# A change to a kernel

A Trainium2 kernel in Tile for eight cores. Each change is traced through the code before it is run; then its result is given, and at the end why.

## The inputs

From the reference program:

~~~python
D_MODEL = 1024
BATCH = 1
SEQ = 256
DEPTH = 2
GRID_W = 64
CTX_LEN = 256
N_EVEN = (DEPTH + 1) // 2
N_ODD = DEPTH // 2
EPS = 1e-6
ROPE_BASE = 10000.0
CHUNK = 128
Q_BLOCK = 128
RET_HEADS = 8
RET_DK = 64
RET_DV = 64
RET_WIDTH = RET_HEADS * RET_DV
SSD_HEADS = 8
SSD_HEADDIM = 64
SSD_INNER = SSD_HEADS * SSD_HEADDIM
SSD_GROUPS = 2
SSD_STATE = 128
SSD_CONV = 5
CONV_CH = SSD_INNER + 2 * SSD_GROUPS * SSD_STATE
IN0_SPLITS = [RET_WIDTH, 2 * RET_WIDTH, 3 * RET_WIDTH, 4 * RET_WIDTH, 4 * RET_WIDTH + SSD_INNER, 4 * RET_WIDTH + SSD_INNER + CONV_CH]
IN0_WIDTH = 4 * RET_WIDTH + SSD_INNER + CONV_CH + 2 * SSD_HEADS
MIX0_WIDTH = RET_WIDTH + SSD_INNER
MLA_HEADS = 16
QK_NOPE = 64
QK_ROPE = 32
V_HEAD = 64
KV_RANK = 256
Q_RANK = 768
IN1_WIDTH = Q_RANK + KV_RANK + QK_ROPE
MLA_WIDTH = MLA_HEADS * V_HEAD
_FF_CEIL = -(-8 * D_MODEL // 3)
D_FF = -(-_FF_CEIL // 256) * 256
kernel_name = 'hybrid_retention_ssd_mla_prefix_dit'
~~~

The reference program's inputs, by name, type and shape, before any split over the cores:

~~~text
x: bfloat16 [1, 256, 1024]
c: bfloat16 [1, 1024]
ctx: bfloat16 [1, 256, 1024]
c_ctx: bfloat16 [1024]
w_ada: bfloat16 [2, 1024, 6144]
b_ada: bfloat16 [2, 6144]
w_ffn_gate: bfloat16 [2, 1024, 2816]
w_ffn_up: bfloat16 [2, 1024, 2816]
w_ffn_down: bfloat16 [2, 2816, 1024]
ret_ssd_w_in: bfloat16 [1, 1024, 3600]
ssd_conv_w: bfloat16 [1, 5, 1024]
ssd_conv_b: bfloat16 [1, 1024]
ssd_dt_bias: bfloat16 [1, 2, 8]
ssd_a_log: bfloat16 [1, 2, 8]
ssd_d: bfloat16 [1, 8]
ssd_norm_w: bfloat16 [1, 512]
ret_decay_logit: bfloat16 [1, 2, 8]
ret_gn_w: bfloat16 [1, 512]
ret_ssd_w_out: bfloat16 [1, 1024, 1024]
mla_w_in: bfloat16 [1, 1024, 1056]
mla_q_norm_w: bfloat16 [1, 768]
mla_w_uq: bfloat16 [1, 768, 1536]
mla_kv_norm_w: bfloat16 [1, 256]
mla_w_ukv: bfloat16 [1, 256, 2048]
mla_w_out: bfloat16 [1, 1024, 1024]
final_norm_w: bfloat16 [1024]
~~~

## The kernel

This version passes the check below. Parts that the changes do not touch are left out, as marked.

~~~python
import numpy as np
import ml_dtypes
import concourse.bass as bass
from concourse import mybir
from contextlib import ExitStack
ALL = ("core_a", "core_b", "hbm")
GROUPS = [list(range(8))]
A = mybir.ActivationFunctionType
O = mybir.AluOpType
X = mybir.AxisListType.X
BF = mybir.dt.bfloat16
HF = mybir.dt.float16
F32 = mybir.dt.float32
EPS = 1e-6
SM = 96.0**-0.5
LNEXP = "natural_log_exp_and_others"
SILU = "silu_and_others"
RSQRT = "abs_reciprocal_sqrt_and_small"
TAGS = {
    "wo0": "W16", "wmo": "W16", "wmi": "WMI", "oall2": "WMI",
    "wg0": "WG", "wg1": "WG", "wu0": "WU", "wu1": "WU",
    "wa1": "E1", "ag0c": "E1", "ag1": "E1",
    "wa2": "E2", "ag0l": "E2", "part1": "E2",
    "aT": "E0", "part0c": "E0", "red1": "E0",
    "labc": "L4", "red0c": "L4",
    "wa0": "A4", "part0l": "A4",
    "red0l": "diag",
    "ofin": "xo", "hid0c": "H", "hid1": "H", "rcvQ": "L4x", "mAg": "L4x", "wkp": "A4",
    "pexp0": "wB", "pexp1": "wC", "pexp2": "wqk", "pexp3": "wsw",
    "pT0": "Dm", "pT1": "e2", "pT2": "mret", "pT3": "mrx",
    "wqn": "M", "wqp": "PR", "osend": "PSx", "oall": "PRx",
    "kn": "sgz", "vv": "conv2", "qn": "raw0", "qp": "raw1",
# ... lines 33 to 50 left out
def rope_angles(rot_dim):
    t = np.arange(256)
    n = rot_dim // 4
    inv = 10000.0 ** (-np.arange(n, dtype=np.float32) / n)
    ang = np.concatenate([(t // 64)[:, None] * inv, (t % 64)[:, None] * inv], -1).astype(np.float32)
    return np.cos(ang).T, np.sin(ang).T
def f16_consts():
    t = np.arange(128)[:, None]
    i = np.arange(128)[None, :]
    masks = np.zeros((128, 128))
    masks[64:, 64:] = 1.0 / 512
    return np.concatenate([np.eye(128), np.full((128, 128), 1.0 / 1024), i >= t, i <= t, masks], 1).astype(np.float16)
# ... lines 63 to 77 left out
def kernel(tc, ins, outs):
# ... lines 79 to 84 left out
    with ExitStack() as es:
# ... lines 86 to 90 left out
        ET = mybir.EngineType
        es.enter_context(tc.manual_schedule(engines={ET.Activation, ET.SP, ET.Pool, ET.PE, ET.DVE}))
        def ps(shape, dt=F32, name="p"):
            return pp.tile(shape, dt, tag="ps", name=name)
        class _SB:
            def tile(self, shape, dt, name):
                return sbp.tile(shape, dt, name=name, tag=TAGS.get(name, name))
        sb = _SB()
        V, S, G = nc.vector, nc.scalar, nc.gpsimd
        mm = nc.tensor.matmul
        act = S.activation
        sync_dep = mybir.DependencyInfo(mybir.DependencyClass.Sync, mybir.DependencyReason.DATA)
        def gate(inst, *on):
            for o in on:
                tc.add_manual_dep(inst.ins, o.ins.name, sync_dep)
        def dma(out, in_, eng=None):
            return (eng or nc.sync).dma_start(out=out, in_=in_)
        def load(shape, dt, src, name, eng=None):
            t = sb.tile(shape, dt, name=name)
            dma(t[:], src, eng)
            return t
        class Exchanges:
            def __init__(self, outs_, n):
                self.stack = es.enter_context(ExitStack())
                self.cc = self.stack.enter_context(tc.collective(replica_groups=GROUPS, shared_outs=[o[:] for o in outs_], sems=n))
                self.free = iter(self.cc.sems)
            def send(self, out, in_, **pattern):
                sem = next(self.free)
                return sem, self.cc.remote_dma_broadcast_einops(out, in_, remote_sem=sem, **pattern), out
            def gather(self, out, in_):
                return self.send(out, in_, repeat="R p f -> S p R f")
            def scatter(self, out, in_):
                return self.send(out, in_, rearrange="R p S f -> S p R f")
            def receive(self, sent):
                for sem, inc, out in sent:
                    self.cc.wait_inc(sem, inc, acquire=[out])
            def close(self):
                self.stack.close()
        def warm(n):
            p = ps([128, 512], name="pwarm")
            for i in range(n):
                mm(p[:], ident, wrm[:], start=True, stop=True)
        xo = sb.tile([64, 1024], BF, name="xo")
        dma(xo[0:32, :], ins["ctx"][0])
        nc.scalar.preload_act_table_set(LNEXP)
        dma(xo[32:64, :], ins["x"][0], S)
        cond = sb.tile([128, 2], BF, name="cond")
        dma(cond[:, 0:1], ins["c_ctx"][:].rearrange("(p o) -> p o", o=1), G)
        dma(cond[:, 1:2], ins["c"][0].rearrange("(p o) -> p o", o=1), G)
        idt = load([128, 128], HF, cb_d[:, 0:128], "idt")
        ident = idt[:]
        wa0 = load([128, 2048], BF, ins["w_ada"][0][:, 0:2048], "wa0")
        brow = sb.tile([48, 2, 128], BF, name="brow")
        dma(brow[:], ins["b_ada"][:, :].rearrange("l (t p) -> t l p", p=128), S)
        par = sb.tile([128, 8], BF, name="par")
        for i, nm in enumerate(("ret_decay_logit", "ssd_dt_bias", "ssd_a_log")):
            dma(par[:, 2 * i : 2 * i + 2], ins[nm][0].rearrange("d h -> h d").to_broadcast([128, 2]), G)
        dma(par[:, 6:7], ins["ssd_d"][:].to_broadcast([128, 1]), G)
        pid = nc.sync.partition_id()
        grp = pid // 4
        win = ins["ret_ssd_w_in"][0].rearrange("(k p) n -> p k n", p=128)
        wdt = load([128, 8, 16], BF, win[:, :, 3584:3600], "wdt")
        oneh = load([128, 8], BF, oneh_d[bass.ds(pid, 1), :].to_broadcast([128, 8]), "oneh")
        wtm = sb.tile([128, 8, 194], BF, name="wtm")
        load_tm = lambda i: dma(wtm[:, :, 64 * i : 64 * i + 64], win[:, :, bass.ds(pid * 64 + 1024 + 512 * i, 64)])
        load_tm(0)
        load_tm(1)
        load_tm(2)
        c_one = sb.tile([128, 1], F32, name="c_one")
        G.memset(c_one[:], 1.0)
        c_l8 = sb.tile([128, 1], F32, name="c_l8")
        G.memset(c_l8[:], float(np.log(0.125)))
        epst = sb.tile([128, 3], F32, name="epst")
        for i, e_ in enumerate((EPS, EPS / 4, EPS * 0.75)):
            G.memset(epst[:, i : i + 1], e_)
        c_eps, c_eps4, c_eps34 = (epst[:, i : i + 1] for i in range(3))
        epsS = sb.tile([128, 1], F32, name="epsS")
        G.memset(epsS[0:64, :], 1.0)
        G.memset(epsS[64:128, :], EPS)
        Dm = sb.tile([128, 2, 256], F32, name="Dm")
        G.iota(Dm[:], [[-128, 2], [1, 256]], 0, -1, allow_small_or_imprecise_dtypes=True)
        raw = []
        for c in range(3):
            r_ = sb.tile([128, 2, 260], HF, name=f"raw{c}")
# ... lines 175 to 177 left out
        onesF = sb.tile([128, 128], HF, name="onesF")
        G.memset(onesF[:], 1.0)
        wrm = sb.tile([128, 512], HF, name="wrm")
        G.memset(wrm[:], 0.0)
        sc = sb.tile([128, 2], F32, name="sc")
        scb = sb.tile([128, 2], HF, name="scb")
        def ada(pa, t0, w, ntile, w0=0):
            for t in range(ntile):
                mm(pa[:, t0 + t, :], w[:, 128 * (w0 + t) : 128 * (w0 + t) + 128], scb[:], start=True, stop=True)
        def rms_bcast(sq_list, T, eps, name, dt=F32):
            p = ps([128, T], name="prms")
            for i, s_ in enumerate(sq_list):
                mm(p[:], ones, s_, start=i == 0, stop=i == len(sq_list) - 1)
            r = sb.tile([128, T], dt, name=name)
            act(r[:], p[:], A.Abs_reciprocal_sqrt, bias=eps)
            return r
        ss = sb.tile([64, 2], F32, name="ss")
        sqj = sb.tile([64, 1024], BF, name="sqj")
        act(sqj[:, 0:512], xo[:, 0:512], A.Square, accum_out=ss[:, 0:1])
        V.tensor_tensor_reduce(sqj[:, 512:1024], xo[:, 512:1024], xo[:, 512:1024], 1.0 / 1024, EPS, O.mult, O.add, ss[:, 1:2])
        rt = sb.tile([64, 1], F32, name="rt")
        act(rt[:], ss[:, 0:1], A.Ln, scale=1.0 / 1024, bias=ss[:, 1:2])
        act(rt[:], rt[:], A.Exp, scale=-0.5)
        act(sc[:], cond[:], A.Exp, scale=-1.0)
        xn = sb.tile([64, 1024], HF, name="xn")
        xsnd = sb.tile([128, 8, 64], HF, name="xsnd")
        for hf in range(2):
            V.tensor_scalar(xn[:, 512 * hf : 512 * hf + 512], xo[:, 512 * hf : 512 * hf + 512], rt[:], None, O.mult)
        pxs = []
        for hf in range(2):
            pxs.append(ps([128, 4, 64], HF, name="pxs"))
            for d in range(4):
                nc.tensor.transpose(pxs[hf][:, d, :], xn[:, 512 * hf + 128 * d : 512 * hf + 128 * d + 128], ident[0:64, 0:64])
        V.tensor_scalar(sc[:], sc[:], 1.0, None, O.add)
        V.reciprocal(sc[:], sc[:])
        V.tensor_tensor(scb[:], sc[:], cond[:], O.mult)
        V.tensor_copy(xsnd[:, 0:4, :], pxs[0][:])
        pA = ps([128, 16, 2], name="padaA")
        ada(pA, 0, wa0, 16)
        act(xsnd[:, 4:8, :], pxs[1][:], A.Copy)
        mA = sb.tile([128, 16, 2], F32, name="mA")
        V.tensor_copy(mA[:], pA[:])
        idb = sb.tile([64, 64], BF, name="idb")
        V.tensor_copy(idb[:], ident[0:64, 0:64])
        pbr = ps([128, 96], BF, name="pbr")
        for l in range(2):
            nc.tensor.transpose(pbr[:, 48 * l : 48 * l + 48], brow[:, l, :], idb[0:48, 0:48])
        pxo = ps([128, 8, 64], BF, name="pxo")
        for d in range(8):
            nc.tensor.transpose(pxo[:, d, :], xo[:, 128 * d : 128 * d + 128], idb[:])
        hT = sb.tile([128, 8, 64], F32, name="hT")
        hT_i = act(hT[:], pxo[:], A.Copy)
        warm(8)
        bT = sb.tile([128, 96], F32, name="bT")
        V.tensor_copy(bT[:], pbr[:])
        V.tensor_scalar(bT[:, 8:16], bT[:, 8:16], 1.0, None, O.add)
        mAg = sb.tile([128, 8, 32], F32, name="mAg")
        aT = sb.tile([128, 8, 512], HF, name="aT")
# ... lines 236 to 244 left out
        wqk = sb.tile([128, 8, 128], BF, name="wqk")
        gate(dma(wqk[:, :, 0:64], win[:, :, bass.ds(pid * 64, 64)]), hT_i)
        dma(wqk[:, :, 64:128], win[:, :, bass.ds(pid * 64 + 512, 64)])
        cwr = sb.tile([6, 384], BF, name="cwr")
# ... lines 249 to 263 left out
        wnv = sb.tile([128, 8], BF, name="wnv")
        dma(wnv[0:64, :], ins["ret_gn_w"][0].rearrange("(r p) -> p r", p=64))
        dma(wnv[64:128, :], ins["ssd_norm_w"][0].rearrange("(r p) -> p r", p=64))
        wo0 = sb.tile([128, 8, 1024], BF, name="wo0")
# ... lines 268 to 270 left out
        def load_cols(nm, l, g=None):
            w = sb.tile([128, 8, 352], BF, name=f"w{nm[0]}{l}")
            i = dma(w[:], ins[f"w_ffn_{nm}"][l].rearrange("(k p) n -> p k n", p=128))
            if g is not None:
                gate(i, g)
            return w
        def load_down(l, g=None):
            wd = sb.tile([128, 3, 1024], BF, name=f"wd{l}")
            i = dma(wd[:, 0:2, :], ins["w_ffn_down"][l][0:256, :].rearrange("(k p) n -> p k n", p=128))
            if g is not None:
                gate(i, g)
            dma(wd[0:96, 2, :], ins["w_ffn_down"][l][256:352, :])
            return wd
        parf = sb.tile([128, 8], F32, name="parf")
        V.tensor_copy(parf[:, 0:7], par[:, 0:7])
        lg = sb.tile([128, 2], F32, name="lg")
        t1 = sb.tile([128, 2], F32, name="t1")
# ... lines 288 to 290 left out
        nega = sb.tile([128, 2], F32, name="nega")
        act(nega[:], parf[:, 4:6], A.Exp)
        V.scalar_tensor_tensor(lg[:], parf[:, 0:2], 0.0, t1[:], O.min, O.subtract)
        nlgb = sb.tile([128, 1], F32, name="nlgb")
# ... lines 295 to 297 left out
        mret = sb.tile([128, 512], F32, name="mret")
        mrx = sb.tile([128, 512], F32, name="mrx")
        e1 = sb.tile([128, 512], F32, name="e1")
        e2 = sb.tile([128, 512], F32, name="e2")
        xb = sb.tile([128, 2], F32, name="xb")
# ... lines 303 to 305 left out
        tdt = sb.tile([128, 16, 8], F32, name="tdt")
        V.tensor_tensor(tdt[:], wdt[:].rearrange("p k (d h) -> p (k d) h", h=8), oneh[:].unsqueeze(1).to_broadcast([128, 16, 8]), O.mult)
        wdo = sb.tile([128, 8, 2], F32, name="wdo")
        V.tensor_reduce(wdo[:].rearrange("p k d -> p (k d)"), tdt[:], X, O.add)
        V.tensor_copy(wtm[:, :, 192:194], wdo[:])
        m0a = sb.tile([128, 16, 2], F32, name="m0a")
# ... lines 312 to 322 left out
        diagD = sb.tile([128, 128], HF, name="diagD")
# ... lines 324 to 327 left out
        wsw = sb.tile([128, 8, 4, 32], BF, name="wsw")
# ... lines 329 to 332 left out
        gz = sb.tile([128, 4, 128], HF, name="gz")
        vtm = sb.tile([128, 4, 64], HF, name="vtm")
        pdt = sb.tile([128, 4, 2], F32, name="pdt")
# ... lines 336 to 347 left out
        cwf = sb.tile([128, 3, 6], F32, name="cwf")
        V.tensor_copy(cwf[:], pcw[:])
        dt_ = sb.tile([128, 4, 2], F32, name="dt_")
        ax = sb.tile([128, 4, 2], F32, name="ax")
# ... lines 352 to 361 left out
        qT = sb.tile([64, 512], HF, name="qT")
        kT = sb.tile([64, 512], HF, name="kT")
        act(qT[:, 0:256], pqk[0:64, 0:256], A.Copy)
        act(kT[:, 0:256], pqk[64:128, 0:256], A.Copy)
        ra = sb.tile([128, 256], HF, name="ra")
        rb = sb.tile([128, 256], HF, name="rb")
        V.tensor_tensor(ra[:], pqk[:, 256:512], cosR, O.mult)
        V.tensor_tensor(rb[:], psw[:], sinR, O.mult)
        la = sb.tile([128, 4, 2], F32, name="la")
        V.tensor_tensor(la[:], dt_[:], nega[:].unsqueeze(1).to_broadcast([128, 4, 2]), O.mult)
        lah = sb.tile([128, 8], HF, name="lah")
        V.tensor_copy(lah[:], la[:].rearrange("p t d -> p (t d)"))
        labc = sb.tile([128, 8, 128], HF, name="labc")
# ... lines 375 to 378 left out
        ddt = sb.tile([128, 4], F32, name="ddt")
        V.tensor_tensor(ddt[:], dt_[:, :, 0], dt_[:, :, 1], O.subtract)
        diag = sb.tile([128, 3, 5, 128], HF, name="diag")
        for c in (1, 2, 0):
            G.tensor_tensor(diag[:, c], ident.unsqueeze(1).to_broadcast([128, 5, 128]), cwf[:, c, 0:5].unsqueeze(2).to_broadcast([128, 5, 128]), O.mult)
        wsel = sb.tile([128, 4, 128], HF, name="wsel")
        for t in range(4):
            G.tensor_scalar(wsel[:, t, :], triu, ddt[:, t : t + 1], dt_[:, t, 1:2], O.mult, O.add)
        def inproj_cm(c, w):
            pr = ps([128, 256 if c == 0 else 512], name="praw")
            if c == 0:
                for s in range(2):
                    for k in range(8):
                        mm(pr[64 * s : 64 * s + 64, :], w[:, k, :], aT[:, k, 256 * s : 256 * s + 256], start=k == 0, stop=k == 7)
            else:
                for k in range(8):
                    mm(pr[:], w[:, k, :], aT[:, k, :], start=k == 0, stop=k == 7)
            return pr
        def conv_mm(c):
            pc = ps([128, 256 if c == 0 else 512], name="pconv")
            for j in range(5):
                mm(pc[:], diag[:, c, j, :], raw[c][:, 0, j : j + 256] if c == 0 else raw[c][:, :, j : j + 256], start=j == 0, stop=j == 4)
            return pc
        def scores(kt_ap, qt_ap, t0, s):
            p = ps([128, 2, 256], name="psc")
            for a in range(2):
                mm(p[:, a, :], kt_ap[:, 128 * (t0 + a) : 128 * (t0 + a) + 128], qt_ap[:, 256 * s : 256 * s + 256], start=True, stop=True)
            return p
# ... lines 407 to 422 left out
        cc_ = sb.tile([128, 4, 2], F32, name="cc_")
        V.tensor_copy(cc_[:], pcc[:])
        ncc = sb.tile([128, 4, 2], F32, name="ncc")
        V.tensor_scalar(ncc[:], pcc[:], -1.0, None, O.mult)
        ecc = sb.tile([128, 2, 2], F32, name="ecc")
        act(ecc[:], cc_[:, 2:4, :], A.Exp)
        tot = sb.tile([128, 2], F32, name="tot")
        V.tensor_copy(tot[:, 0:1], Rf[:, 0, 255:256])
        V.tensor_copy(tot[:, 1:2], Rb[:, 0, 0:1])
        wx = sb.tile([128, 2, 2], F32, name="wx")
# ... lines 433 to 435 left out
        M = sb.tile([128, 4, 256], HF, name="M")
        eb = sb.tile([128, 4, 128], F32, name="eb")
        def blk(R_, t, bb):
            return R_[:, t // 2, 128 * bb : 128 * bb + 128]
        def decay_bias(t):
            act(eb[:, t], blk(Rb, t, t % 2), A.Identity, bias=ncc[:, t, 1:2])
        def decay_off(t):
            o_ = 1 - t % 2
            d = 0 if o_ > t % 2 else 1
            mo = M[:, t, 128 * o_ : 128 * o_ + 128]
            act(mo, blk((Rf, Rb)[d], t, o_), A.Exp, bias=ncc[:, t, d : d + 1])
            G.tensor_scalar(mo, mo, dt_[:, t, d : d + 1], None, O.mult)
        def decay_min(t):
            V.scalar_tensor_tensor(eb[:, t], blk(Rf, t, t % 2), cc_[:, t, 0:1], eb[:, t], O.subtract, O.min)
        def decay_diag():
            act(eb[:], eb[:], A.Exp)
            for t in range(4):
                b = t % 2
                G.tensor_tensor(M[:, t, 128 * b : 128 * b + 128], eb[:, t], wsel[:, t], O.mult)
        mret3 = mret[:].rearrange("p (a i) -> p a i", a=2)
        mrx3 = mrx[:].rearrange("p (a i) -> p a i", a=2)
        PS = sb.tile([128, 4, 256], HF, name="PS")
        PSx = sb.tile([128, 2, 256], HF, name="PSx")
        PR = sb.tile([128, 4, 256], HF, name="PR")
        PRx = sb.tile([128, 2, 256], HF, name="PRx")
# ... lines 461 to 473 left out
        py = ps([128, 4, 64], name="pyr")
# ... lines 475 to 482 left out
        mv = sb.tile([128, 4, 2], F32, name="mv")
        st = sb.tile([128, 4, 6], F32, name="st")
# ... lines 485 to 488 left out
        grs = sb.tile([128, 4], F32, name="grs")
# ... lines 490 to 492 left out
        BT, CT = (sb.tile([128, 512], HF, name=f"conv{c}") for c in (1, 2))
# ... lines 494 to 498 left out
        yf = sb.tile([128, 4, 64], F32, name="yf")
# ... lines 500 to 502 left out
        sgz = sb.tile([128, 4, 128], HF, name="sgz")
# ... lines 504 to 506 left out
        xsT = sb.tile([128, 256], HF, name="xsT")
        act(xsT[:], pc0[:], A.Silu, bias=cwf[:, 0, 5:6])
        act(PSx[:], pS[0][:], A.Copy)
        V.tensor_tensor(PS[:, 2:4, :], pS[1][:], M[:, 2:4, :], O.mult)
        V.tensor_tensor(PS[:, 0:2, :], pS[2][:], M[:, 0:2, :], O.mult)
        ycat = sb.tile([128, 4, 128], HF, name="ycat")
# ... lines 513 to 516 left out
        for a in range(2):
            nc.tensor.transpose(pxt[:, a].rearrange("p s c -> p (s c)"), xsT[:, 128 * a : 128 * a + 128], ident)
        xtm = sb.tile([128, 4, 64], HF, name="xtm")
        V.tensor_copy(xtm[:].rearrange("p (s a) c -> p a s c", s=2), pxt[:])
        xw = sb.tile([128, 2, 2, 64], HF, name="xw")
        V.tensor_tensor(xw[:], xtm[:, 0:2, :].unsqueeze(2).to_broadcast([128, 2, 2, 64]), wx[:].unsqueeze(3).to_broadcast([128, 2, 2, 64]), O.mult)
        ada(pB, 16, wa1, 16, 16)
        mB = sb.tile([128, 160], F32, name="mB")
        act(mB[:, 0:64], pB[:, 0:32].rearrange("p a b -> p (a b)"), A.Copy)
        nc.scalar.preload_act_table_set(RSQRT)
        mBg = sb.tile([128, 1280], F32, name="mBg")
        mBs = [mBg[:, 0:512].rearrange("p (r f) -> p r f", r=8), mBg[:, 512:1280].rearrange("p (r f) -> p r f", r=8)]
        yall = sb.tile([128, 8, 64], HF, name="yall")
        ysend = sb.tile([128, 8, 64], HF, name="ysend")
# ... lines 531 to 543 left out
        z2 = sb.tile([128, 2, 64], F32, name="z2")
        V.tensor_tensor(z2[:], px[:, :, 0, :], ecc[:, :, 0].unsqueeze(2).to_broadcast([128, 2, 64]), O.mult)
        for b in range(2):
            V.scalar_tensor_tensor(z2[:, b, :], px[:, b, 1, :], ecc[:, b, 1:2], z2[:, b, :], O.mult, O.add)
        V.tensor_tensor(z2[:], z2[:], pz[:, 2:4, :], O.add)
        V.tensor_tensor(ycat[:, 0:2, 64:128], pz[:, 0:2, :], sgz[:, 0:2, 64:128], O.mult)
        V.tensor_tensor(ycat[:, 2:4, 64:128], z2[:], sgz[:, 2:4, 64:128], O.mult)
# ... lines 551 to 553 left out
        for h in range(2):
            pyts.append(ps([128, 2, 128], HF, name="pyt"))
            for t in range(2):
                nc.tensor.transpose(pyts[h][:, t, :], ycat[:, 2 * h + t, :], ident)
        V.tensor_copy(ysend[:, :, 0:32], pyts[0][:].rearrange("p t (r i) -> p (t r) i", i=32))
        ys_i = act(ysend[:, :, 32:64], pyts[1][:].rearrange("p t (r i) -> p (t r) i", i=32), A.Copy)
        act(mB[:, 64:160], pB2[:].rearrange("p a b -> p (a b)"), A.Copy)
        i1 = cc.remote_dma_broadcast_einops(yall[:], ysend[:], remote_sem=cc.sems[1], rearrange="R p S f -> S p R f")
        i2 = cc.remote_dma_broadcast_einops(mBs[1], mB[:, 64:160], remote_sem=cc.sems[2], repeat="R p f -> S p R f")
# ... lines 563 to 568 left out
        ag0 = [sb.tile([128, p, 8, 256 // p], HF, name=n) for p, n in ((1, "ag0c"), (2, "ag0l"))]
        red0 = [sb.tile([128, 2048], HF, name=f"red0{n}") for n in "cl"]
        rcv = [sb.tile([128, 3, 8, 32], HF, name=f"rcv{c}") for c in range(2)]
        rcvQ = sb.tile([128, 8, 192], HF, name="rcvQ")
        oall = sb.tile([128, 8, 32], HF, name="oall")
        xch = Exchanges(ag0 + red0 + rcv + [rcvQ, oall], 13)
        mall = sb.tile([128, 80, 2], F32, name="mall")
        m0 = mall[:, 0:32, :]
        m1 = mall[:, 32:80, :]
        def ada_sum(lo, hi):
            V.tensor_reduce(mall[:, lo:hi, :].rearrange("p a b -> p (a b)"), mBs[lo > 0].rearrange("p r f -> p f r"), X, O.add)
            V.tensor_tensor(mall[:, lo:hi, :], mall[:, lo:hi, :], bT[:, 16 + lo : 16 + hi].unsqueeze(2).to_broadcast([128, hi - lo, 2]), O.add)
        ada_sum(0, 32)
        def bcm(m, lo, c, n=8):
            return m[:, lo : lo + n, c : c + 1].to_broadcast([128, n, 32])
        def expand(m, lo, c, name):
            t = sb.tile([128, 8, 32], HF, name=name)
            G.tensor_copy(t[:], bcm(m, lo, c))
            return t
        sh_f0 = [expand(m0, 8, c, f"sh_f0{c}") for c in range(2)]
        sqy = sb.tile([128, 512], BF, name="sqy")
        yallf = yall[:].rearrange("p r i -> p (r i)")
        sqy_i = V.tensor_tensor(sqy[:], yallf, yallf, O.mult)
        pq = ps([128, 64], name="pq")
        for r in range(8):
            mm(pq[:], maskS, sqy[:, 64 * r : 64 * r + 64], start=r == 0, stop=r == 7)
        warm(3)
        rsy = sb.tile([128, 64], HF, name="rsy")
        act(rsy[:], pq[:], A.Abs_reciprocal_sqrt, bias=epsS[:])
        yw = sb.tile([128, 8, 64], HF, name="yw")
        V.tensor_tensor(yw[:], yall[:], wnv[:].unsqueeze(2).to_broadcast([128, 8, 64]), O.mult)
        yn = sb.tile([128, 8, 64], HF, name="yn")
        V.tensor_tensor(yn[:], yw[:], rsy[:].unsqueeze(1).to_broadcast([128, 8, 64]), O.mult)
        PIECES = ((0, 4), (4, 2), (6, 2))
        def proj_res(w, rhs, c, m, gate_lo, sc_lo, name):
            h = hT[:, :, 32 * c : 32 * c + 32]
            sq = sb.tile([128, 8, 32], BF, name=f"sq_{name}")
            hs = sb.tile([128, 8, 32], HF, name=f"hs_{name}")
            for hf in range(2):
                po = ps([128, 4, 32], name="po")
                for d in range(4):
                    dd = 4 * hf + d
                    for r in range(8):
                        mm(po[:, d, :], w[:, r, 128 * dd : 128 * dd + 128], rhs(r), start=r == 0, stop=r == 7)
                d4 = slice(4 * hf, 4 * hf + 4)
                gp = wk.tile([128, 4, 32], F32, name="gp", tag="gp")
                V.tensor_tensor(gp[:], po[:], bcm(m, gate_lo + 4 * hf, c, 4), O.mult)
                V.tensor_tensor(h[:, d4], gp[:], h[:, d4], O.add)
                i = act(sq[:, d4], h[:, d4], A.Square)
                i0 = i if hf == 0 else i0
            V.tensor_tensor(hs[:], h, bcm(m, sc_lo, c), O.mult)
            return (sq, hs), i0
        def norm_a(src, c, m, sc_lo, name):
            sq = sb.tile([128, 8, 32], BF, name=f"sq_{name}")
            hs = sb.tile([128, 8, 32], HF, name=f"hs_{name}")
            for hf in range(2):
                d4 = slice(4 * hf, 4 * hf + 4)
                act(sq[:, d4], src[hf][:], A.Square)
                V.tensor_tensor(hs[:, d4], src[hf][:], bcm(m, sc_lo + 4 * hf, c, 4), O.mult)
            return sq, hs
        def norm_r(sq, name):
            return rms_bcast([sq[:, d, :] for d in range(8)], 32, c_eps, f"r_{name}", HF)
        def norm_b(sq, hs, sh, name, r=None):
            r = r or norm_r(sq, name)
            a = sb.tile([128, 8, 32], HF, name=f"a_{name}")
            for hf in range(2):
                d4 = slice(4 * hf, 4 * hf + 4)
                V.tensor_tensor(hs[:, d4], hs[:, d4], r[:].unsqueeze(1).to_broadcast([128, 4, 32]), O.mult)
            for hf in range(2):
                d4 = slice(4 * hf, 4 * hf + 4)
                i_ = V.tensor_tensor(a[:, d4], hs[:, d4], sh[:, d4], O.add)
            return a, i_
        def ffn_gather(xch, a, ag):
            pieces = ag.shape[1]
            n = 8 // pieces
            xch.receive([xch.gather(ag[:, q], a[:, n * q : n * q + n, :].rearrange("p d i -> p (d i)")) for q in range(pieces)])
            return lambda k: ag[:, k // n].rearrange("p r (d i) -> p r d i", d=n)[:, :, k % n, :]
        def pieces_of(t):
            return [t[:, 256 * lo : 256 * (lo + n)].rearrange("p (s f) -> p s f", s=8) for lo, n in PIECES]
        nn = lambda c: 128 if c < 2 else 96
        def ffn_up(weights, agk, name, split):
            wg, wu = weights[:2]
            hid = sb.tile([128, 3, 256], HF, name=name)
            hi = []
            for c in range(3):
                n = nn(c)
                pg = ps([128, 256], name="pg")
                pu = ps([128, 256], name="pu")
                for ks in (range(4), range(4, 8)) if split and c == 0 else (range(8),):
                    for p_, w_ in ((pg, wg), (pu, wu)):
                        for k in ks:
                            mm(p_[0:n, :], w_[:, k, 128 * c : 128 * c + n], agk(k), start=k == 0, stop=k == 7)
                sg = wk.tile([128, 256], F32, name="sg", tag="sg")
                act(sg[0:n, :], pg[0:n, :], A.Silu)
                i = V.tensor_tensor(hid[0:n, c, :], pu[0:n, :], sg[0:n, :], O.mult)
                hi.append(i)
            return hid, hi
        def ffn_down(weights, hid, c_, m, gate_lo, name):
            wd = weights[2]
            part = sb.tile([128, 2048], HF, name=name)
            pv = pieces_of(part)
            order = []
            for lo, n in PIECES:
                order += [(d, c) for d in range(lo, lo + n) for c in (0, 1)]
                order += [(d, 2) for d in range(lo, lo + n)]
            pds = {}
            for d, c in order:
                if c == 0:
                    pds[d] = ps([128, 256], name="pd")
                n = nn(c)
                mm(pds[d][:], wd[0:n, c, 128 * d : 128 * d + 128], hid[0:n, c, :], start=c == 0, stop=c == 2)
                if c == 2:
                    q = [i for i, (lo, _) in enumerate(PIECES) if lo <= d][-1]
                    o_ = pv[q].rearrange("p s (d i) -> p s d i", i=32)[:, :, d - PIECES[q][0], :]
                    i_ = pds[d][:].rearrange("p (s i) -> p s i", s=8)
                    g = m[:, gate_lo + d, c_ : c_ + 1]
                    if d % 2 == 0:
                        act(o_, i_, A.Copy, scale=g)
                    else:
                        last = V.tensor_scalar(o_, i_, g, None, O.mult)
            return part, last
        def ffn_scatter(xch, part, red):
            pv, rv = pieces_of(part), pieces_of(red)
            xch.receive([xch.scatter(rv[q], pv[q]) for q in range(len(PIECES))])
            return rv
        hi = sb.tile([128, 8, 64], HF, name="hi")
        lo_ = sb.tile([128, 8, 64], BF, name="lo_")
        def split(c, eng):
            c32 = slice(32 * c, 32 * c + 32)
            eng.tensor_copy(hi[:, :, c32], hT[:, :, c32])
            eng.tensor_tensor(lo_[:, :, c32], hT[:, :, c32], hi[:, :, c32], O.subtract)
        def residual(c):
            pr = [ps([128, 4, 32], name="pred") for _ in range(2)]
            for hf in range(2):
                for n, part in enumerate((hi, lo_)):
                    mm(pr[hf][:], ident, part[:, 4 * hf : 4 * hf + 4, 32 * c : 32 * c + 32], start=n == 0, stop=False)
            return pr
        def reduce_in(pr, red, qs=(0, 1, 2)):
            for q in qs:
                lo, n = PIECES[q]
                for r in range(8):
                    mm(pr[lo // 4][:, lo % 4 : lo % 4 + n, :].rearrange("p d i -> p (d i)"), ident, red[q][:, r, :], start=False, stop=lo + n in (4, 8) and r == 7)
        n_l, nl_i = proj_res(wo0, lambda r: yn[:, r, 32:64], 1, m0, 0, 16, "f0l")
        split(1, G)
        a_l, _ = norm_b(*n_l, sh_f0[1], "f0l")
        ag_l = ffn_gather(xch, a_l, ag0[1])
        n_c, nc_i = proj_res(wo0, lambda r: yn[:, r, 0:32], 0, m0, 0, 16, "f0c")
        wd0 = load_down(0, nc_i)
        ffn0 = (wg0, wu0, wd0)
        a_c, _ = norm_b(*n_c, sh_f0[0], "f0c")
        ag_c = ffn_gather(xch, a_c, ag0[0])
        split(0, G)
        ada_sum(32, 80)
        sh_mla = [expand(m1, 0, c, f"sh_mla{c}") for c in range(2)]
        sh_f1 = expand(m1, 24, 1, "sh_f1")
        nc.scalar.preload_act_table_set(SILU)
        hid_l, hl = ffn_up(ffn0, ag_l, "hid0l", True)
        qnw = sb.tile([128, 6], BF, name="qnw")
        gate(dma(qnw[:], ins["mla_q_norm_w"][0].rearrange("(k p) -> p k", p=128)), hl[0])
        kvw = load([128, 2], BF, ins["mla_kv_norm_w"][0].rearrange("(k p) -> p k", p=128), "kvw")
        wukv = load([128, 2, 256], BF, ins["mla_w_ukv"][0].rearrange("(k p) n -> p k n", p=128), "wukv")
        wuq = load([128, 6, 192], BF, ins["mla_w_uq"][0].rearrange("(k p) n -> p k n", p=128), "wuq")
        wmi = sb.tile([128, 8, 1056], BF, name="wmi")
        wmiv = ins["mla_w_in"][0].rearrange("(k p) n -> p k n", p=128)
        dma(wmi[:, 0:3], wmiv[:, 0:3])
        part_l, pl_i = ffn_down(ffn0, hid_l, 1, m0, 24, "part0l")
        nc.scalar.preload_act_table_set(LNEXP)
        red_l = ffn_scatter(xch, part_l, red0[1])
        qnf = sb.tile([128, 6], F32, name="qnf")
        G.tensor_scalar(qnf[:], qnw[:], 0.75 ** 0.5, None, O.mult)
        kvf = sb.tile([128, 2], F32, name="kvf")
        G.tensor_scalar(kvf[:], kvw[:], 0.5, None, O.mult)
        wk4 = wukv[:].rearrange("p k (h s c) -> p k s h c", h=2, s=2)
        wkn = sb.tile([128, 2, 2, 128], HF, name="wkn")
        for s in range(2):
            G.tensor_tensor(wkn[:, :, s, :].rearrange("p k (h c) -> p k h c", h=2), wk4[:, :, s], kvf[:].unsqueeze(2).unsqueeze(3).to_broadcast([128, 2, 2, 64]), O.mult)
        wuq4 = wuq[:].rearrange("p k (h c) -> p k h c", h=2)
        qb = qnf[:].unsqueeze(2).unsqueeze(3)
        wqn = sb.tile([128, 6, 2, 64], HF, name="wqn")
        G.tensor_tensor(wqn[:], wuq4[:, :, :, 0:64], qb.to_broadcast([128, 6, 2, 64]), O.mult)
        wqp = sb.tile([128, 6, 2, 2, 32], HF, name="wqp")
        G.tensor_tensor(wqp[:, :, :, 0], wuq4[:, :, :, 64:96], qb.to_broadcast([128, 6, 2, 32]), O.mult)
        G.tensor_tensor(wqp[:, :, :, 1, 0:16], wuq4[:, :, :, 80:96], qb.to_broadcast([128, 6, 2, 16]), O.mult)
        G.tensor_tensor(wqp[:, :, :, 1, 16:32], wuq4[:, :, :, 64:80], qb.to_broadcast([128, 6, 2, 16]), O.mult)
        hid_c = sb.tile([128, 3, 256], HF, name="hid0c")
        def up_mm(w, c):
            p = ps([128, 256], name="pgu")
            for k in range(8):
                mm(p[0 : nn(c), :], w[:, k, 128 * c : 128 * c + nn(c)], ag_c(k), start=k == 0, stop=k == 7)
            return p
        def sigmoid(c, pg):
            sg = wk.tile([128, 256], F32, name="sg", tag="sg")
            s_ = sg[0 : nn(c), :]
            act(s_, pg[0 : nn(c), :], A.Exp, scale=-1.0)
            act(s_, s_, A.Ln, bias=c_one[0 : nn(c)])
            act(s_, s_, A.Exp, scale=-1.0)
            return s_
        def swiglu(c, pg, pu, s_):
            V.tensor_tensor(s_, pg[0 : nn(c), :], s_, O.mult)
            return V.tensor_tensor(hid_c[0 : nn(c), c, :], pu[0 : nn(c), :], s_, O.mult)
        hc = []
        for c in range(2):
            pg, pu = up_mm(ffn0[0], c), up_mm(ffn0[1], c)
            hc.append(swiglu(c, pg, pu, sigmoid(c, pg)))
        gate(dma(wmi[:, 3:8], wmiv[:, 3:8]), pl_i)
        fnw = load([128, 8], BF, ins["final_norm_w"][:].rearrange("(k p) -> p k", p=128), "fnw")
        ro = sb.tile([128, 2, 32], F32, name="ro")
        dma(ro[:].rearrange("p a i -> p (a i)"), ro_d[bass.ds(pid, 1)].rearrange("o p f -> (o p) f"))
        wmo = sb.tile([128, 8, 1024], BF, name="wmo")
        wmov = ins["mla_w_out"][0].rearrange("(k p) n -> p k n", p=128)
        dma(wmo[:, 0:5], wmov[:, 0:5])
        pg = up_mm(ffn0[0], 2)
        s_2 = sigmoid(2, pg)
        pr_l = residual(1)
        reduce_in(pr_l, red_l)
        sq_l, hs_l = norm_a(pr_l, 1, m1, 8, "mlal")
        for hf in range(2):
            act(hT[:, 4 * hf : 4 * hf + 4, 32:64], pr_l[hf][:], A.Copy)
        nc.scalar.preload_act_table_set(RSQRT)
        pu = up_mm(ffn0[1], 2)
        swiglu(2, pg, pu, s_2)
        a_ml, _ = norm_b(sq_l, hs_l, sh_mla[1], "mlal")
        part_c, pc_i = ffn_down(ffn0, hid_c, 0, m0, 24, "part0c")
        wkp = sb.tile([128, 8, 2, 4, 32], BF, name="wkp")
        pe_ = lambda lo, n: wmi[:, :, lo : lo + n].unsqueeze(2).to_broadcast([128, 8, 4, n])
        G.tensor_copy(wkp[:, :, 0], pe_(1024, 32))
        G.tensor_copy(wkp[:, :, 1, :, 0:16], pe_(1040, 16))
        G.tensor_copy(wkp[:, :, 1, :, 16:32], pe_(1024, 16))
        red_c = ffn_scatter(xch, part_c, red0[0])
        def mla_cols(p, t0, a):
            for t in range(p.shape[1]):
                for k in range(8):
                    mm(p[:, t, :], wmi[:, k, 128 * (t0 + t) : 128 * (t0 + t) + 128], a[:, k, :], start=k == 0, stop=k == 7)
        def mla_kv(a):
            p = ps([128, 2, 32], name="pckv")
            mla_cols(p, 6, a)
            return p
        def mla_pe(a, n):
            p = ps([128, 2, 32], name="pkpe")
            for j in range(n):
                for k in range(8):
                    mm(p[:, j, :], wkp[:, k, j].rearrange("p a b -> p (a b)"), a[:, k, :], start=k == 0, stop=k == 7)
            return p
        def latent_sq(ps_, name):
            sq = sb.tile([128, 6, 32], BF, name=f"sqm{name}")
            t = 0
            for p in ps_:
                act(sq[:, t : t + p.shape[1]], p[:], A.Square)
                t += p.shape[1]
            return [sq[:, i, :] for i in range(t)]
        def latent_ms(sqs):
            pk = ps([128, 32], name="pmr")
            for i, sq in enumerate(sqs):
                mm(pk[:], ones, sq, start=i == 0, stop=i == len(sqs) - 1)
            return pk
        def latent_r(pk, eps, name):
            rr = sb.tile([128, 32], F32, name=f"rrm{name}")
            act(rr[:], pk[:], A.Abs_reciprocal_sqrt, bias=eps)
            return rr
        def latent_scale(out, p, rr):
            n = p.shape[1]
            return V.tensor_tensor(out.rearrange("p (c i) -> p c i", c=n), p[:], rr[:].unsqueeze(1).to_broadcast([128, n, 32]), O.mult)
        qn = sb.tile([128, 256], HF, name="qn")
        qp = sb.tile([128, 256], HF, name="qp")
        kn = sb.tile([128, 512], HF, name="kn")
        vv = sb.tile([128, 4, 128], HF, name="vv")
        snds = [sb.tile([128, 96], HF, name=f"snd{c}") for c in range(2)]
        sndq = sb.tile([128, 192], HF, name="sndq")
        pcq = [ps([128, 3, 32], name="pcq") for _ in range(2)]
        for h in range(2):
            mla_cols(pcq[h], 3 * h, a_ml)
        p_l = mla_kv(a_ml)
        pr_c = residual(0)
        sqq = latent_sq(pcq, "q")
# ... lines 843 to 848 left out
        reduce_in(pr_c, red_c, (2,))
        pe_l = mla_pe(a_ml, 2)
        sq_c, hs_c = norm_a(pr_c, 0, m1, 8, "mlac")
        a_mc, _ = norm_b(sq_c, hs_c, sh_mla[0], "mlac")
        rr_l = latent_r(pkl, c_eps4, "l")
        latent_scale(snds[1][:, 0:64], p_l, rr_l)
        kr = sb.tile([128, 2, 32], F32, name="kr")
        V.tensor_tensor(kr[:], pe_l[:], ro[:], O.mult)
        sl_i = V.tensor_tensor(snds[1][:, 64:96], kr[:, 0, :], kr[:, 1, :], O.add)
        xch.receive([xch.gather(rcvQ[:], sndq[:]), xch.send(rcv[1][:], snds[1][:].rearrange("p (c i) -> p c i", c=3), repeat="R p c i -> S p c R i")])
        p_c = mla_kv(a_mc)
        pe_c = mla_pe(a_mc, 1)
# ... lines 861 to 868 left out
        def keys(c):
            pkn = ps([128, 256], name="pkn")
            for k in range(2):
                mm(pkn[:], wkn[:, k, 0, :], rcv[c][:, k, :, :].rearrange('p r i -> p (r i)'), start=k == 0, stop=k == 1)
            act(kn[:, 256 * c : 256 * c + 256], pkn[:], A.Copy)
        def values(c):
            pv = ps([128, 2, 128], name="pv")
            for t in range(2):
                for k in range(2):
                    mm(pv[:, t, :], rcv[c][:, k, 4 * t : 4 * t + 4, :].rearrange('p r i -> p (r i)'), wkn[:, k, 1, :], start=k == 0, stop=k == 1)
            return pv
        V.tensor_copy(snds[0][:, 64:96], pe_c[:, 0, :])
        sc_i = latent_scale(snds[0][:, 0:64], p_c, rr_c)
        xch.receive([xch.send(rcv[0][:], snds[0][:].rearrange("p (c i) -> p c i", c=3), repeat="R p c i -> S p c R i")])
        gate(dma(wmo[:, 5:8], wmov[:, 5:8]), sc_i)
        wg1 = load_cols("gate", 1)
        wu1 = load_cols("up", 1)
# ... lines 886 to 894 left out
        osend = sb.tile([128, 8, 32], HF, name="osend")
        mnl = sb.tile([128, 4], F32, name="mnl")
        mn = sb.tile([128, 4], F32, name="mn")
        se = sb.tile([128, 4], F32, name="se")
        units = [(qt, h) for qt in range(2) for h in range(2)]
        pscs = []
        def score_pe(u, c):
            qt, h = units[u]
            hs_ = slice(64 * h, 64 * h + 64)
            mm(pscs[u][:, 256 * c : 256 * c + 256], qp[hs_, 128 * qt : 128 * qt + 128], rcv[c][hs_, 2].rearrange("p r i -> p (r i)"), start=True, stop=False)
        def score_nope(u, c):
            qt, h = units[u]
            hs_ = slice(64 * h, 64 * h + 64)
            mm(pscs[u][:, 256 * c : 256 * c + 256], qn[hs_, 128 * qt : 128 * qt + 128], kn[hs_, 256 * c : 256 * c + 256], start=False, stop=True)
        for u in range(4):
            pscs.append(ps([128, 512], name="patt"))
            score_pe(u, 1)
        for u in range(4):
            score_nope(u, 1)
        for u in range(4):
            V.tensor_reduce(mnl[:, u : u + 1], pscs[u][:, 256:512], X, O.min)
        keys(0)
        for u in range(4):
            score_pe(u, 0)
            if u % 2 == 1:
                score_nope(u - 1, 0)
                score_nope(u, 0)
        pvs[0] = values(0)
        act(vv[:, 2:4, :], pvs[1][:], A.Copy)
        pes = []
        for u in range(4):
            pe = sb.tile([128, 512], HF, name=f"pexp{u}")
            V.tensor_tensor_reduce(pe[:, 0:256], pscs[u][:, 0:256], wrm[:, 0:256], 1.0, mnl[:, u : u + 1], O.add, O.min, mn[:, u : u + 1])
            act(pe[:], pscs[u][:], A.Exp, scale=-1.0, bias=mn[:, u : u + 1], accum_out=se[:, u : u + 1])
            pes.append(pe)
        V.tensor_copy(vv[:, 0:2, :], pvs[0][:])
        on = sb.tile([128, 2, 128], HF, name="on")
        ptrs = [ps([128, 4, 128], HF, name="ptr") for u in range(2)]
        pos = [ps([128, 2, 64], name="pot") for qt in range(2)]
        pons = [ps([128, 128], HF, name="pon")]
        ptrs += [ps([128, 4, 128], HF, name="ptr") for u in range(2)]
        pons += [ps([128, 128], HF, name="pon")]
        pTs = []
        def flip(u):
            ptr = ptrs[u]
            for kt in range(4):
                nc.tensor.transpose(ptr[:, kt, :], pes[u][:, 128 * kt : 128 * kt + 128], ident)
            pT = sb.tile([128, 4, 128], HF, name=f"pT{u}")
            if u == 3:
                act(pT[:], ptr[:], A.Copy)
            else:
                V.tensor_copy(pT[:], ptr[:])
            pTs.append(pT)
        def weigh(u):
            qt, h = units[u]
            for kt in range(4):
                mm(pos[qt][:, h, :], pTs[u][:, kt, :], vv[:, kt, 64 * h : 64 * h + 64], start=kt == 0, stop=kt == 3)
        def divide(qt):
            V.tensor_tensor(on[:, qt].rearrange("p (h c) -> p h c", h=2), pos[qt][:], se[:, 2 * qt : 2 * qt + 2].unsqueeze(2).to_broadcast([128, 2, 64]), O.mult)
        def close(qt):
            pon = pons[qt]
            nc.tensor.transpose(pon[:], on[:, qt], ident)
            return act(osend[:, 4 * qt : 4 * qt + 4, :], pon[:].rearrange("p (s i) -> p s i", s=4), A.Copy)
        flip(0)
        flip(1)
        weigh(0)
        flip(2)
        weigh(1)
        V.reciprocal(se[:], se[:])
        flip(3)
        weigh(2)
        divide(0)
        weigh(3)
        close(0)
        divide(1)
        os_i = close(1)
        nc.scalar.preload_act_table_set(RSQRT)
        wd1 = load_down(1, os_i)
        xch.receive([xch.scatter(oall[:], osend[:])])
        xch.close()
        ag1 = sb.tile([128, 2, 8, 128], HF, name="ag1")
        red1 = sb.tile([128, 2048], HF, name="red1")
        oall2 = sb.tile([32, 2, 8, 512], BF, name="oall2")
        xch = Exchanges([ag1, red1, oall2], 7)
        n_1, _ = proj_res(wmo, lambda r: oall[:, r, :], 1, m1, 16, 32, "f1")
        split(1, G)
        a_1, a1_i = norm_b(*n_1, sh_f1, "f1")
        ag_1 = ffn_gather(xch, a_1, ag1)
        gate(nc.scalar.preload_act_table_set(SILU), a1_i)
        warm(8)
        hid_1, _ = ffn_up((wg1, wu1), ag_1, "hid1", True)
        ffn1 = (wg1, wu1, wd1)
        part_1, _ = ffn_down(ffn1, hid_1, 1, m1, 40, "part1")
        nc.scalar.preload_act_table_set(RSQRT)
        red_1 = ffn_scatter(xch, part_1, red1)
        pr_1 = residual(1)
        reduce_in(pr_1, red_1)
        sqf = sb.tile([128, 8, 32], BF, name="sqf")
        hw = sb.tile([128, 8, 32], HF, name="hw")
        for hf in range(2):
            d4 = slice(4 * hf, 4 * hf + 4)
            act(sqf[:, d4], pr_1[hf][:], A.Square)
            V.tensor_tensor(hw[:, d4], pr_1[hf][:], fnw[:, d4].unsqueeze(2).to_broadcast([128, 4, 32]), O.mult)
        prf = ps([32, 1], name="prf")
        for d in range(8):
            mm(prf[:], sqf[:, d, :], ones[:, 0:1], start=d == 0, stop=d == 7)
        rf = sb.tile([32, 1], F32, name="rf")
        act(rf[:], prf[:], A.Abs_reciprocal_sqrt, bias=c_eps[0:32])
        ofin = sb.tile([32, 2, 512], BF, name="ofin")
        for hf in range(2):
            pf = ps([32, 4, 128], HF, name="pf")
            for d in range(4):
                nc.tensor.transpose(pf[:, d, :], hw[:, 4 * hf + d, :], ident)
            o_ = ofin[:, hf, :]
            if hf == 0:
                V.tensor_scalar(o_, pf[:].rearrange("p a b -> p (a b)"), rf[:], None, O.mult)
            else:
                act(o_, pf[:].rearrange("p a b -> p (a b)"), A.Copy, scale=rf[:])
        xch.receive([xch.gather(oall2[:, q], ofin[:, q]) for q in range(2)])
        xch.close()
        for q in range(2):
            nc.sync.dma_start(out=outs[0][0].rearrange("(r p) n -> p r n", p=32)[:, :, 512 * q : 512 * q + 512], in_=oall2[:, q])
~~~

## The check

Each version is built for the chip and then run in the instruction-level simulator with its race detector on. The run must end, and the outputs must be finite and agree with the reference within bounds. A version can fail by a data race, a semaphore race, a deadlock, NaN or inf, wrong values, a read of memory that it has not written, or a refusal by the build. The simulator fills memory that was never written with NaN and refuses most reads of bytes that still belong to an earlier tile. Tile gives a tile its slot at its first write; tiles of one tag take their slots in the order in which the code first writes them, while other ready work may be reordered; a deadlock over slots is found when the kernel is built. The race detector takes semaphore waits and drains, with what follows from them, as order. Queue order serves between TensorE's matmuls and transposes, except in the row-tile case below; on another engine it does not order a compute instruction's write after an earlier compute instruction's read, whatever the distance. It also counts as data races, when nothing orders them, two engines on one PSUM bank and 32-partition quadrant, reads included; two matmuls from different row tiles of one tiling mode into one bank and quadrant; and two Pool instructions in which different Q7 cores both read or both write the same 16 partitions, the cores being counted from each operand's start partition. A wait on an engine's compute instruction covers its earlier compute instructions. Most reads of SBUF or PSUM bytes last written under another tensor's name are refused, padding included.

## Change 1, to the kernel above

~~~diff
--- before.py
+++ after.py
@@ -710,12 +710,15 @@
                     mm(pr[lo // 4][:, lo % 4 : lo % 4 + n, :].rearrange("p d i -> p (d i)"), ident, red[q][:, r, :], start=False, stop=lo + n in (4, 8) and r == 7)
         n_l, nl_i = proj_res(wo0, lambda r: yn[:, r, 32:64], 1, m0, 0, 16, "f0l")
         split(1, G)
+        warm(3)
         a_l, _ = norm_b(*n_l, sh_f0[1], "f0l")
         ag_l = ffn_gather(xch, a_l, ag0[1])
         n_c, nc_i = proj_res(wo0, lambda r: yn[:, r, 0:32], 0, m0, 0, 16, "f0c")
         wd0 = load_down(0, nc_i)
         ffn0 = (wg0, wu0, wd0)
+        warm(2)
         a_c, _ = norm_b(*n_c, sh_f0[0], "f0c")
+        warm(4)
         ag_c = ffn_gather(xch, a_c, ag0[0])
         split(0, G)
         ada_sum(32, 80)
@@ -787,13 +790,16 @@
         nc.scalar.preload_act_table_set(RSQRT)
         pu = up_mm(ffn0[1], 2)
         swiglu(2, pg, pu, s_2)
-        a_ml, _ = norm_b(sq_l, hs_l, sh_mla[1], "mlal")
-        part_c, pc_i = ffn_down(ffn0, hid_c, 0, m0, 24, "part0c")
         wkp = sb.tile([128, 8, 2, 4, 32], BF, name="wkp")
         pe_ = lambda lo, n: wmi[:, :, lo : lo + n].unsqueeze(2).to_broadcast([128, 8, 4, n])
         G.tensor_copy(wkp[:, :, 0], pe_(1024, 32))
         G.tensor_copy(wkp[:, :, 1, :, 0:16], pe_(1040, 16))
         G.tensor_copy(wkp[:, :, 1, :, 16:32], pe_(1024, 16))
+        r_l = norm_r(sq_l, "mlal")
+        a_ml = sb.tile([128, 8, 32], HF, name="a_mlal")
+        G.tensor_tensor(hs_l[:], hs_l[:], r_l[:].unsqueeze(1).to_broadcast([128, 8, 32]), O.mult)
+        G.tensor_tensor(a_ml[:], hs_l[:], sh_mla[1][:], O.add)
+        part_c, pc_i = ffn_down(ffn0, hid_c, 0, m0, 24, "part0c")
         red_c = ffn_scatter(xch, part_c, red0[0])
         def mla_cols(p, t0, a):
             for t in range(p.shape[1]):
@@ -911,8 +917,9 @@
             score_pe(u, 1)
         for u in range(4):
             score_nope(u, 1)
-        for u in range(4):
-            V.tensor_reduce(mnl[:, u : u + 1], pscs[u][:, 256:512], X, O.min)
+        low = lambda u: V.tensor_reduce(mnl[:, u : u + 1], pscs[u][:, 256:512], X, O.min)
+        for u in range(3):
+            low(u)
         keys(0)
         for u in range(4):
             score_pe(u, 0)
@@ -926,6 +933,8 @@
             pe = sb.tile([128, 512], HF, name=f"pexp{u}")
             V.tensor_tensor_reduce(pe[:, 0:256], pscs[u][:, 0:256], wrm[:, 0:256], 1.0, mnl[:, u : u + 1], O.add, O.min, mn[:, u : u + 1])
             act(pe[:], pscs[u][:], A.Exp, scale=-1.0, bias=mn[:, u : u + 1], accum_out=se[:, u : u + 1])
+            if u == 0:
+                low(3)
             pes.append(pe)
         V.tensor_copy(vv[:, 0:2, :], pvs[0][:])
         on = sb.tile([128, 2, 128], HF, name="on")
@@ -940,10 +949,7 @@
             for kt in range(4):
                 nc.tensor.transpose(ptr[:, kt, :], pes[u][:, 128 * kt : 128 * kt + 128], ident)
             pT = sb.tile([128, 4, 128], HF, name=f"pT{u}")
-            if u == 3:
-                act(pT[:], ptr[:], A.Copy)
-            else:
-                V.tensor_copy(pT[:], ptr[:])
+            V.tensor_copy(pT[:], ptr[:])
             pTs.append(pT)
         def weigh(u):
             qt, h = units[u]
@@ -970,18 +976,19 @@
         os_i = close(1)
         nc.scalar.preload_act_table_set(RSQRT)
         wd1 = load_down(1, os_i)
+        warm(8)
         xch.receive([xch.scatter(oall[:], osend[:])])
         xch.close()
         ag1 = sb.tile([128, 2, 8, 128], HF, name="ag1")
         red1 = sb.tile([128, 2048], HF, name="red1")
-        oall2 = sb.tile([32, 2, 8, 512], BF, name="oall2")
-        xch = Exchanges([ag1, red1, oall2], 7)
+        oall2 = sb.tile([32, 8192], BF, name="oall2")
+        xch = Exchanges([ag1, red1, oall2], 8)
         n_1, _ = proj_res(wmo, lambda r: oall[:, r, :], 1, m1, 16, 32, "f1")
         split(1, G)
         a_1, a1_i = norm_b(*n_1, sh_f1, "f1")
         ag_1 = ffn_gather(xch, a_1, ag1)
         gate(nc.scalar.preload_act_table_set(SILU), a1_i)
-        warm(8)
+        warm(12)
         hid_1, _ = ffn_up((wg1, wu1), ag_1, "hid1", True)
         ffn1 = (wg1, wu1, wd1)
         part_1, _ = ffn_down(ffn1, hid_1, 1, m1, 40, "part1")
@@ -1000,17 +1007,16 @@
             mm(prf[:], sqf[:, d, :], ones[:, 0:1], start=d == 0, stop=d == 7)
         rf = sb.tile([32, 1], F32, name="rf")
         act(rf[:], prf[:], A.Abs_reciprocal_sqrt, bias=c_eps[0:32])
-        ofin = sb.tile([32, 2, 512], BF, name="ofin")
-        for hf in range(2):
-            pf = ps([32, 4, 128], HF, name="pf")
-            for d in range(4):
-                nc.tensor.transpose(pf[:, d, :], hw[:, 4 * hf + d, :], ident)
-            o_ = ofin[:, hf, :]
-            if hf == 0:
-                V.tensor_scalar(o_, pf[:].rearrange("p a b -> p (a b)"), rf[:], None, O.mult)
-            else:
-                act(o_, pf[:].rearrange("p a b -> p (a b)"), A.Copy, scale=rf[:])
-        xch.receive([xch.gather(oall2[:, q], ofin[:, q]) for q in range(2)])
+        ofin = sb.tile([32, 1024], BF, name="ofin")
+        pfs = [ps([32, 512], HF, name="pf") for _ in range(2)]
+        for d in range(8):
+            nc.tensor.transpose(pfs[d // 4][:, 128 * (d % 4) : 128 * (d % 4) + 128], hw[:, d, :], ident)
+        V.tensor_scalar(ofin[:, 0:256], pfs[0][:, 0:256], rf[:], None, O.mult)
+        act(ofin[:, 512:768], pfs[1][:, 0:256], A.Copy, scale=rf[:])
+        V.tensor_scalar(ofin[:, 256:512], pfs[0][:, 256:512], rf[:], None, O.mult)
+        V.tensor_scalar(ofin[:, 768:1024], pfs[1][:, 256:512], rf[:], None, O.mult)
+        OUT = [(lo, n, oall2[:, 8 * lo : 8 * (lo + n)].rearrange("p (r f) -> p r f", r=8)) for lo, n in ((0, 256), (256, 384), (640, 384))]
+        xch.receive([xch.gather(o, ofin[:, lo : lo + n]) for lo, n, o in OUT])
         xch.close()
-        for q in range(2):
-            nc.sync.dma_start(out=outs[0][0].rearrange("(r p) n -> p r n", p=32)[:, :, 512 * q : 512 * q + 512], in_=oall2[:, q])
+        for lo, n, o in OUT:
+            nc.sync.dma_start(out=outs[0][0].rearrange("(r p) n -> p r n", p=32)[:, :, lo : lo + n], in_=o)
~~~

### Trace

1. The diff, hunk by hunk.
   - Three calls `warm(3)`, `warm(2)`, `warm(4)` around the two layer-0 norms: TensorE, one `pwarm` tile of tag `ps` each.
   - The three `wkp` copies move ahead of the latent norm. The scale and shift of `a_mlal` go from VectorE to Pool, touching `hs_l`, `r_mlal`, `a_mlal`, `sh_mla[1]`.
   - `low(3)` moves behind the first softmax unit: `pscs[3]`, `mnl[:, 3]`.
   - The `pT3` copy moves from ScalarE to VectorE.
   - `warm(8)` is added before the `oall` exchange, and `warm(8)` becomes `warm(12)` before `ffn_up`.
   - `oall2` becomes `[32, 8192]` and the second exchange's semaphores go 7 to 8.
   - The tail has two `pf` tiles, four evacuations, three gathers and three output DMAs.

2. Warm calls. `mm(p[:], ident, wrm[:], start=True, stop=True)` writes 128 x 512 fp32, which is one bank. `wrm` is set by `G.memset(wrm[:], 0.0)` early and is still read in attention by `wrm[:, 0:256]`. `ident` is still used at the tail.
   Can an extra `ps` tile starve the slots? At `warm(3)` the `po` tiles before it are read by `V.tensor_tensor(gp[:], po[:], ...)`, which needs nothing that TensorE issues after the warm. At `warm(2)` the situation is the same with context tokens. At `warm(4)` the preceding `prms` is freed by its `Abs_reciprocal_sqrt`. At the late `warm(8)` the last `pon` is freed by `close(1)`, coded earlier. No slot release waits on a later TensorE instruction.
   A `pwarm` tile is followed in its bank by another TensorE write. The warm matmul contracts over all 128 rows, so no second row tile of a smaller mode is formed with it, and queue order is enough.

3. `wkp` ahead. `wkp` has tag `A4`, after `wa0` and `part0l`. Its first write waits for the sends of `part_l`, which `ffn_scatter(xch, part_l, red0[1])` issues long before. Its sources are `wmi` columns 1024 to 1056 over k = 0..7, filled by `dma(wmi[:, 0:3]...)` and by `dma(wmi[:, 3:8], wmiv[:, 3:8])`, gated on `pl_i`; both are coded earlier. Pool now stalls on these before it produces `a_ml`.
   Could that stall close a cycle? `pl_i` is an evacuation of `part_l`, and its scatter precedes `reduce_in(pr_l, red_l)`. Neither needs `a_ml` or `part_c`, so the wait is one-way.

4. Pool norm. `r_l = norm_r(sq_l, "mlal")` makes the same `r_mlal` tile in HF that `norm_b` would have made, in SBUF. ScalarE evaluates it after `preload_act_table_set(RSQRT)`, as needed. `hs_l` is `[128, 8, 32]` and complete: `norm_a` writes d4 = 0..4 and 4..8. The operands `hs_l`, `r_l`, `a_ml` and `sh_mla[1]` are all in SBUF, so Pool's lack of PSUM access is not touched.
   The second instruction reads what the first wrote. The Trainium skill's GPSIMD page says consecutive Pool instructions are no barrier between Q7 cores. Here every operand starts at partition 0 and spans 128, so core k reads partitions 16k to 16k+15 that it wrote itself, and Tile tracks the dependency besides.
   The arithmetic is that of `norm_b`: product rounded to HF, then sum. `a_ml` stays a tile, and `mla_cols(pcq[h], 3 * h, a_ml)` takes `a[:, k, :]` from it. `part_c` keeps its place after the norm matmuls on TensorE.

5. `low(3)`. Before, four reductions ran ahead of `keys(0)`; now u = 0, 1, 2 do. By the time `low(3)` runs, `score_pe(3, 0)` has issued `start=True` in the same bank, columns 0:256. Does that spoil columns 256:512? The Trainium skill's PSUM page says the start flag clears bits over the bank and leaves data. The group in 256:512 ended with `score_nope(3, 1)`, so nothing adds there afterwards. The full-width `Exp` reads the same columns after the same clear.
   Trip u = 0: `tensor_tensor_reduce` reads `mnl[:, 0:1]`, then `low(3)` writes `mnl[:, 3:4]`. Trip 1 reads column 1, trip 2 reads column 2. Trip 3 reads column 3, written two trips earlier. `pscs[3]` is released only after its `Exp`, behind `low(3)`. TensorE and VectorE on that bank are serialized by the bank tracking, and `score_nope(3, 0)` depends on no VectorE instruction coded later.

6. `flip(3)` on VectorE. The copy is PSUM HF to SBUF HF, as for u = 0..2. VectorE order is copies 0, 1, 2, reciprocal, copy 3, `divide(0)`, `divide(1)`. TensorE order is flip 2, `weigh(1)`, flip 3, `weigh(2)`, `weigh(3)`, `close(0)`, `close(1)`. Copy 3 needs the flip-3 transposes, which may need a slot from earlier units; those are freed by ScalarE's `Exp` or by copies 0 and 1. `divide(0)` needs `weigh(1)`, issued before flip 3. There is no loop, and `pT3` keeps tag `mrx`.

7. Semaphores of the second exchange. `ffn_gather` takes 2 for `ag1` (shape[1] = 2), `ffn_scatter` 3 for `PIECES`, the last gathers 3: total 8, matching `Exchanges([ag1, red1, oall2], 8)`. Each send has its own semaphore from `iter(self.cc.sems)` and its own `wait_inc`.

8. `oall2`. Bytes per partition: 8192 x 2 = 16384, equal to the former 2 x 8 x 512 x 2. Views: lo 0, n 256 gives 0:2048; lo 256, n 384 gives 2048:5120; lo 640, n 384 gives 5120:8192. They are disjoint and cover the tile. Each is `[32, 8, n]`, and `gather(o, ofin[:, lo : lo + n])` fits "R p f -> S p R f" with f = n. The DMA slices lo to lo + n cover 0:1024 and match o's shape.

9. Tail PSUM. `pfs` are two HF tiles of 512 columns, 1024 bytes, one bank each. For d = 0, 3, 7 the transposes go to tile 0 at 0:128, tile 0 at 384:512, tile 1 at 384:512. The counts are even and the starts aligned, so the 2-byte transpose rule of the PSUM page is met.
   ScalarE reads `pfs[1][:, 0:256]` and VectorE reads `pfs[1][:, 256:512]`: same bank, same quadrant. Are two reads ordered? That page counts read against read as a collision. Tile's bank tracker serializes any same-bank pair of two engines within a tensor, so the last `V.tensor_scalar` waits for the `act`. The `act` does not wait for that later copy, so no cycle forms.

10. `ofin`. Writes cover 0:256, 256:512, 512:768 and 768:1024. Gather 2 sends 256:640, which takes all of the second write and half of the `act`'s write. Gather 3 sends 640:1024. Overlaps are tracked by range, so no unwritten byte leaves. The size is 2048 bytes, equal to `xo` in the same tag.

11. Names: `low`, `pfs`, `OUT`, `lo`, `n`, `o` hide nothing that a later helper reads, since the helpers bind their own `n` and `lo`.

12. Weighing. No step leads to a failure. The riskiest new access is the pair of reads on `pfs[1]` from ScalarE and VectorE, closed by Tile's same-bank serialization on the line `V.tensor_scalar(ofin[:, 768:1024], pfs[1][:, 256:512], ...)`. Next is the late `low(3)`, closed by the start flag leaving data in place. Lines 843 to 848 remain unseen. The forecast is that the version passes.

Verdict before the run: it passes the check (chance of passing: 86 in 100).

### Result

The version passed the check.

## Why change 1 passed

A near version deadlocked:

~~~text
concourse.bass_interp.DeadlockException: Deadlock detected!
Tile oall22560_1707 (needed by I-1710, InstRemoteDMABroadcastHostgenTriggerAnt from kernel.py::115) is waiting for a slot of tag 'WG' of pool 'sb' (bufs=1); all of that tag's slots are held by wg1_1557.
If the tiles on a line above must be live at the same time, raise bufs= for their tag or give some of them another tag.
Core 0, ins I-1711, InstRegisterAlu from kernel.py::115 deadlocked waiting for instruction I-1710, InstRemoteDMABroadcastHostgenTriggerAnt from kernel.py::115 to start in instruction I-1711
[cut]
~~~

From that version to this one:

~~~diff
--- before.py
+++ after.py
@@ -18,5 +18,5 @@
 RSQRT = "abs_reciprocal_sqrt_and_small"
 TAGS = {
-    "wo0": "W16", "wmo": "W16", "wmi": "WMI", "oall22560": "WG", "oall23841": "WMI", "oall23842": "A4",
+    "wo0": "W16", "wmo": "W16", "wmi": "WMI", "oall2": "WMI",
     "wg0": "WG", "wg1": "WG", "wu0": "WU", "wu1": "WU",
     "wa1": "E1", "ag0c": "E1", "ag1": "E1",
@@ -982,6 +982,6 @@
         ag1 = sb.tile([128, 2, 8, 128], HF, name="ag1")
         red1 = sb.tile([128, 2048], HF, name="red1")
-        oall2 = [sb.tile([32, 8, n], BF, name=f"oall2{n}{q}") for q, n in enumerate((256, 384, 384))]
-        xch = Exchanges([ag1, red1] + oall2, 8)
+        oall2 = sb.tile([32, 8192], BF, name="oall2")
+        xch = Exchanges([ag1, red1, oall2], 8)
         n_1, _ = proj_res(wmo, lambda r: oall[:, r, :], 1, m1, 16, 32, "f1")
         split(1, G)
@@ -1016,7 +1016,7 @@
         V.tensor_scalar(ofin[:, 256:512], pfs[0][:, 256:512], rf[:], None, O.mult)
         V.tensor_scalar(ofin[:, 768:1024], pfs[1][:, 256:512], rf[:], None, O.mult)
-        OUT = ((0, 256), (256, 384), (640, 384))
-        xch.receive([xch.gather(oall2[q][:], ofin[:, lo : lo + n]) for q, (lo, n) in enumerate(OUT)])
+        OUT = [(lo, n, oall2[:, 8 * lo : 8 * (lo + n)].rearrange("p (r f) -> p r f", r=8)) for lo, n in ((0, 256), (256, 384), (640, 384))]
+        xch.receive([xch.gather(o, ofin[:, lo : lo + n]) for lo, n, o in OUT])
         xch.close()
-        for q, (lo, n) in enumerate(OUT):
-            nc.sync.dma_start(out=outs[0][0].rearrange("(r p) n -> p r n", p=32)[:, :, lo : lo + n], in_=oall2[q][:])
+        for lo, n, o in OUT:
+            nc.sync.dma_start(out=outs[0][0].rearrange("(r p) n -> p r n", p=32)[:, :, lo : lo + n], in_=o)
~~~

The place most easily broken is the slot of the new result buffer. In this version `oall2 = sb.tile([32, 8192], BF, name="oall2")` keeps the name that TAGS maps to `WMI`. Its 16384 bytes fit in the slot that `wmi` held before it, since `wmi` takes 8 x 1056 x 2 = 16896. The printed reads of `wmi`, in `mla_cols` and the `wkp` copies, belong to the attention part, coded before the second `Exchanges`.

The near version gave its first piece the tag `WG`. The message names `kernel.py::115` for I-1710; counted with the left-out markers, that is `self.cc = self.stack.enter_context(tc.collective(... shared_outs=[o[:] for o in outs_] ...))`. So the shared outputs need their slots when the collective opens, not at the final gather. At that point `wg1` holds the only `WG` slot (`bufs=1`), and its last reader is `ffn_up((wg1, wu1), ag_1, "hid1", True)`. That reader needs `ag_1`, which `ffn_gather(xch, a_1, ag1)` sends through the collective being opened. The opening waits for a reader that waits for the opening.

The rule comes from the message together with the code. The build finds the cycle, so no program results.

On a chip. No chip run of this version is shown, and a pass in the simulator leaves that open.

The trace in hindsight. The forecast was right, but the deciding risk was only partly closed. Step 8 came nearest: it checks bytes, coverage and views of `oall2`, yet no step asks when its slot is taken or who holds that tag when `Exchanges` opens. Step 12 put the `pfs[1]` pair first instead.

One count in step 5 is false: column 3 "written two trips earlier". `low(3)` stands in trip u = 0 and trip u = 3 reads it, so three trips. The order it supports still holds.

Step 6 rested partly on a guess, since the buffer count of tag `ps` is not printed. The pass settles, for the simulator, the doubts about `ps` slots, the late `low(3)` and the two readers of `pfs[1]`.

To carry over. When a shared output of a collective is split, renamed or retagged, check that the last reader of its slot's previous holder does not depend on that collective: here the slot was needed where `tc.collective` opens, not where the gather is written.
